# A change to a kernel

A Trainium2 kernel in Tile. Each change is traced through the code before it is run; then its result is given, and at the end why.

## The reference

~~~python
import jax, jax.numpy as jnp
from jax import lax
import numpy as np
D_MODEL = 2048
BATCH = 1
SEQ = 256
DEPTH = 2
CHUNK = 64
N_MIXERS = 2
EPS = 1e-6
GLA_HEADS = 4
GLA_DK = D_MODEL // 2
GLA_DV = D_MODEL
GLA_DK_HEAD = GLA_DK // GLA_HEADS
GLA_DV_HEAD = GLA_DV // GLA_HEADS
GLA_GATE_RANK = 16
GLA_TAU = 16.0
GLA_IN = 2 * GLA_DK + 2 * GLA_DV + GLA_GATE_RANK
SGU_WIDTH = D_MODEL
SGU_BLOCK = 128
SGU_GROUPS = 8
SGU_GROUP_DIM = SGU_WIDTH // SGU_GROUPS
SGU_IN = 3 * SGU_WIDTH
N_GLA_LAYERS = (DEPTH + 1) // 2
N_SGU_LAYERS = DEPTH // 2
kernel_name = "hybrid_gla_sgu_sandwich_trunk"
def rmsnorm(x, gain):
    xf = x.astype(jnp.float32)
    y = xf * lax.rsqrt(jnp.mean(xf * xf, axis=-1, keepdims=True) + EPS)
    return (y * gain.astype(jnp.float32)).astype(x.dtype)
def gla_mixer(h, w_in, w_gate2, b_gate, o_gain, w_out):
    B, S, _ = h.shape
    nc = S // CHUNK
    proj = h @ w_in
    q, k, v, g, glr = jnp.split(
        proj, [GLA_DK, 2 * GLA_DK, 2 * GLA_DK + GLA_DV, 2 * GLA_DK + 2 * GLA_DV], axis=-1)
    log_a = jax.nn.log_sigmoid((glr @ w_gate2 + b_gate).astype(jnp.float32)) / GLA_TAU
    def to_chunks(t, dh):
        return t.astype(jnp.float32).reshape(B, nc, CHUNK, GLA_HEADS, dh).transpose(1, 0, 3, 2, 4)
    qc = to_chunks(q, GLA_DK_HEAD) * (GLA_DK_HEAD ** -0.5)
    kc = to_chunks(k, GLA_DK_HEAD)
    vc = to_chunks(v, GLA_DV_HEAD)
    la = to_chunks(log_a, GLA_DK_HEAD)
    bcum = jnp.cumsum(la, axis=3)
    b_end = bcum[:, :, :, -1:, :]
    k_dec = kc * jnp.exp(b_end - bcum)
    decay = jnp.exp(b_end[:, :, :, 0, :])
    def step(state, xs):
        q_i, k_i, v_i, d_i = xs
        state = state * d_i[..., None] + jnp.einsum('bhck,bhcv->bhkv', k_i, v_i)
        return state, jnp.einsum('bhck,bhkv->bhcv', q_i, state)
    s0 = jnp.zeros((B, GLA_HEADS, GLA_DK_HEAD, GLA_DV_HEAD), jnp.float32)
    _, o = lax.scan(step, s0, (qc, k_dec, vc, decay))
    o = o.transpose(1, 0, 3, 2, 4).reshape(B, S, GLA_HEADS, GLA_DV_HEAD)
    o = o * lax.rsqrt(jnp.mean(o * o, axis=-1, keepdims=True) + EPS)
    o = o.reshape(B, S, GLA_DV) * o_gain.astype(jnp.float32)
    o = o.astype(h.dtype) * jax.nn.silu(g)
    return o @ w_out
def sgu_mixer(h, w_in, ln_gain, ln_bias, w_spatial, b_spatial, w_out):
    B, S, _ = h.shape
    nb = S // SGU_BLOCK
    proj = h @ w_in
    u, v, g = jnp.split(proj, 3, axis=-1)
    u = jax.nn.gelu(u)
    vf = jax.nn.gelu(v).astype(jnp.float32)
    mu = jnp.mean(vf, axis=-1, keepdims=True)
    var = jnp.mean(jnp.square(vf - mu), axis=-1, keepdims=True)
    vn = (vf - mu) * lax.rsqrt(var + EPS) * ln_gain.astype(jnp.float32) + ln_bias.astype(jnp.float32)
    vn = vn.reshape(B, nb, SGU_BLOCK, SGU_GROUPS, SGU_GROUP_DIM)
    pos_chunk = jnp.arange(SGU_BLOCK) // CHUNK
    mask = pos_chunk[:, None] >= pos_chunk[None, :]
    ws = jnp.where(mask[None], w_spatial, 0).astype(jnp.float32)
    vs = jnp.einsum('gij,bnjgd->bnigd', ws, vn) \
        + b_spatial.astype(jnp.float32).T[None, None, :, :, None]
    vs = vs.reshape(B, S, SGU_WIDTH).astype(h.dtype)
    return (u * vs * jax.nn.silu(g)) @ w_out
def setup_inputs(seed: int = 0) -> dict:
    key = jax.random.key(seed)
    ks = jax.random.split(key, 15)
    f32 = jnp.float32
    nrm = lambda k, shape, scale: jax.random.normal(k, shape, f32) * scale
    return {
        "x": nrm(ks[0], (BATCH, SEQ, D_MODEL), 1.0),
        "norm_pre": 1.0 + nrm(ks[1], (DEPTH, D_MODEL), 0.02),
        "norm_post": 1.0 + nrm(ks[2], (DEPTH, D_MODEL), 0.02),
        "gla_w_in": nrm(ks[3], (N_GLA_LAYERS, D_MODEL, GLA_IN), D_MODEL ** -0.5),
        "gla_w_gate2": nrm(ks[4], (N_GLA_LAYERS, GLA_GATE_RANK, GLA_DK), GLA_GATE_RANK ** -0.5),
        "gla_b_gate": nrm(ks[5], (N_GLA_LAYERS, GLA_DK), 0.1),
        "gla_o_gain": 1.0 + nrm(ks[6], (N_GLA_LAYERS, GLA_DV), 0.02),
        "gla_w_out": nrm(ks[7], (N_GLA_LAYERS, GLA_DV, D_MODEL), GLA_DV ** -0.5),
        "sgu_w_in": nrm(ks[8], (N_SGU_LAYERS, D_MODEL, SGU_IN), D_MODEL ** -0.5),
        "sgu_ln_gain": 1.0 + nrm(ks[9], (N_SGU_LAYERS, SGU_WIDTH), 0.02),
        "sgu_ln_bias": nrm(ks[10], (N_SGU_LAYERS, SGU_WIDTH), 0.02),
        "sgu_w_spatial": nrm(ks[11], (N_SGU_LAYERS, SGU_GROUPS, SGU_BLOCK, SGU_BLOCK), SGU_BLOCK ** -0.5),
        "sgu_b_spatial": 1.0 + nrm(ks[12], (N_SGU_LAYERS, SGU_GROUPS, SGU_BLOCK), 0.1),
        "sgu_w_out": nrm(ks[13], (N_SGU_LAYERS, SGU_WIDTH, D_MODEL), SGU_WIDTH ** -0.5),
    }
def reference(x, norm_pre, norm_post, gla_w_in, gla_w_gate2, gla_b_gate, gla_o_gain,
              gla_w_out, sgu_w_in, sgu_ln_gain, sgu_ln_bias, sgu_w_spatial, sgu_b_spatial,
              sgu_w_out):
    for i in range(DEPTH):
        h = rmsnorm(x, norm_pre[i])
        j = i // N_MIXERS
        if i % N_MIXERS == 0:
            y = gla_mixer(h, gla_w_in[j], gla_w_gate2[j], gla_b_gate[j], gla_o_gain[j], gla_w_out[j])
        else:
            y = sgu_mixer(h, sgu_w_in[j], sgu_ln_gain[j], sgu_ln_bias[j], sgu_w_spatial[j],
                          sgu_b_spatial[j], sgu_w_out[j])
        x = x + rmsnorm(y, norm_post[i])
    return x
_drawn_inputs = setup_inputs
def setup_inputs(seed=0):
    import zlib
    import numpy as np
    out = dict(_drawn_inputs(seed))
    spreads = {}
    factors = {}
    for name, (base, spread) in spreads.items():
        noise = np.random.default_rng([zlib.crc32(name.encode()), seed]).standard_normal(out[name].shape)
        drawn = base * np.exp(spread * noise) if base else spread * noise
        out[name] = __import__('jax').numpy.asarray(drawn.astype(out[name].dtype))
    for name, factor in factors.items():
        out[name] = (out[name] * factor).astype(out[name].dtype)
    return out
~~~

## The kernel

This version passes the check below.

~~~python
from contextlib import ExitStack
import concourse.bass as bass
import concourse.tile as tile
from concourse import mybir
from concourse.masks import make_identity
from concourse._compat import with_exitstack
F32 = mybir.dt.float32
F32R = mybir.dt.float32r
BF16 = mybir.dt.bfloat16
AF = mybir.ActivationFunctionType
ALU = mybir.AluOpType
PSUM = bass.MemoryType.PSUM
P = 128
EPS = 1e-6
CHUNK = 64
HEADS = 4
RANK = 16
TAU = 16.0
GROUPS = 8
KC = 2
LAG = 4
AHEAD = 4
WARM = 16
SLOTS = 22
RAWS = 4
SPLITS = 6
@with_exitstack
def trunk(
    ctx: ExitStack,
    tc: tile.TileContext,
    x: bass.AP,
    norm_pre: bass.AP,
    norm_post: bass.AP,
    gla_w_in: bass.AP,
    gla_w_gate2: bass.AP,
    gla_b_gate: bass.AP,
    gla_o_gain: bass.AP,
    gla_w_out: bass.AP,
    sgu_w_in: bass.AP,
    sgu_ln_gain: bass.AP,
    sgu_ln_bias: bass.AP,
    sgu_w_spatial: bass.AP,
    sgu_b_spatial: bass.AP,
    sgu_w_out: bass.AP,
    out: bass.AP,
):
    nc = tc.nc
    D = x.shape[2]
    KT = D // P
    NT = x.shape[1] // P
    DK = D // 2
    NJ = DK // P
    JH = NJ // HEADS
    DV = D // HEADS
    GD = D // GROUPS
    xf = x[0]
    of = out[0]
    C = CHUNK
    S4 = [P, 4, NT * P]
    const = ctx.enter_context(tc.tile_pool(name="const", bufs=1))
    slots = ctx.enter_context(tc.tile_pool(name="slots", bufs=SLOTS))
    wraw = ctx.enter_context(tc.tile_pool(name="wraw", bufs=RAWS))
    wsp = ctx.enter_context(tc.tile_pool(name="wsp", bufs=SPLITS))
    gains = ctx.enter_context(tc.tile_pool(name="gains", bufs=3))
    work = ctx.enter_context(tc.tile_pool(name="work", bufs=5))
    stat = ctx.enter_context(tc.tile_pool(name="stat", bufs=1))
    acc = ctx.enter_context(tc.tile_pool(name="acc", bufs=4, space=PSUM))
    tps = ctx.enter_context(tc.tile_pool(name="tps", bufs=2, space=PSUM))
    aux = ctx.enter_context(tc.tile_pool(name="aux", bufs=2, space=PSUM))
    def small(name, n=1):
        return stat.tile([P, n], F32, name=name, tag=name)
    def slot(shape, dtype, name):
        return slots.tile(shape, dtype, name=name, tag="slot")
    def w512(name, dtype=F32):
        return work.tile([P, 512], dtype, name=name, tag="w512")
    def load(parts, c):
        w = sum(n for _, _, n in parts)
        raw = wraw.tile([P, KC, w], F32, name="raw", tag="raw")
        at = 0
        for src, c0, n in parts:
            nc.sync.dma_start(
                raw[:, :, at : at + n],
                src[c * KC * P : (c + 1) * KC * P, c0 : c0 + n].rearrange("(a p) n -> p a n", p=P),
            )
            at += n
        return raw
    def split(raw):
        shape = [P, KC, raw.shape[2]]
        hi = wsp.tile(shape, F32R, name="whi", tag="whi")
        lo = wsp.tile(shape, F32R, name="wlo", tag="wlo")
        nc.scalar.copy(hi, raw)
        nc.vector.tensor_tensor(lo, raw, hi.bitcast(F32), op=ALU.subtract)
        return hi, lo
    NS = KT // KC
    class Stream:
        def __init__(self, groups, boundaries):
            self.groups = groups
            self.steps = [(g, c) for g in range(len(groups)) for c in range(NS)]
            self.raw, self.split, self.ps, self.live = {}, {}, {}, []
            n = len(self.steps)
            self.order = []
            i = 0
            turns = [b * NS + d for b in boundaries for d in (-LAG, 0) if b * NS + d < n]
            while i < n:
                m = LAG if i in turns else 1
                self.order += [(i + d, t) for t in range(NT) for d in range(m)]
                i += m
        def load(self, i):
            if i < len(self.steps) and i not in self.raw:
                g, c = self.steps[i]
                self.raw[i] = load(self.groups[g]["parts"], c)
        def fetch(self, i):
            if i < len(self.steps) and i not in self.split:
                self.load(i)
                self.split[i] = split(self.raw[i])
        def start(self, gen):
            if gen is not None:
                self.live.append([0, gen])
        def advance(self):
            for e in list(self.live):
                if e[0] > 0:
                    e[0] -= 1
                    continue
                try:
                    e[0] = (next(e[1]) or 1) - 1
                except StopIteration:
                    self.live.remove(e)
        def part(self, i, t):
            g, c = self.steps[i]
            grp = self.groups[g]
            w = sum(n for _, _, n in grp["parts"])
            if c == 0:
                self.ps[g, t] = acc.tile([P, 512], F32, name="acc", tag="acc")
            pt = self.ps[g, t][:, :w]
            ah, al = grp["lhs"]()
            sl = slice(t * P, (t + 1) * P)
            wh, wl = self.split[i]
            for k in range(KC):
                kt = c * KC + k
                xh, xl = ah[kt // 4][:, kt % 4, sl], al[kt // 4][:, kt % 4, sl]
                nc.tensor.matmul(pt, xh, wh[:, k, :], start=kt == 0, stop=False)
                nc.tensor.matmul(pt, xh, wl[:, k, :], start=False, stop=False)
                nc.tensor.matmul(pt, xl, wh[:, k, :], start=False, stop=kt == KT - 1)
            if t == 0 and c == 2 and "pre" in grp:
                self.start(grp["pre"]())
            if c == NS - 1:
                self.start(grp["done"](t, pt))
        def run(self):
            freed, at = 0, 0
            for i, t in self.order:
                self.part(i, t)
                self.advance()
                if t == NT - 1:
                    freed = i + 1
                at = max(at, i)
                for j in range(at + 1, min(at + AHEAD, freed + SPLITS - 1) + 1):
                    self.fetch(j)
            while self.live:
                self.advance()
    def split_T(dst, t, c, tp):
        ah, al = dst
        sl = slice(t * P, (t + 1) * P)
        nc.scalar.copy(ah[c][:, :, sl], tp)
        nc.vector.tensor_tensor(al[c][:, :, sl], tp, ah[c][:, :, sl].bitcast(F32), op=ALU.subtract)
    def transpose4(src):
        tp = tps.tile([P, 4, P], F32, name="tp", tag="tp")
        for k in range(4):
            nc.tensor.transpose(tp[:, k, :], src[:, k * P : (k + 1) * P], ident)
        return tp
    def new_T(name):
        return (
            [slot(S4, F32R, f"{name}h{c}") for c in range(4)],
            [slot(S4, F32R, f"{name}l{c}") for c in range(4)],
        )
    def rstd(sumsq, n, name):
        ms = small(name + "_ms")
        nc.vector.tensor_scalar(ms, sumsq, 1.0 / n, EPS, op0=ALU.mult, op1=ALU.add)
        r = small(name)
        nc.gpsimd.tensor_tensor(r, ms, mhalf, op=ALU.pow)
        return r
    def sumsq(src, dst):
        sq = work.tile([P, 512], BF16, name="sq", tag="sq", bufs=2)
        nc.scalar.activation(sq[:, : src.shape[1]], src, AF.Square, accum_out=dst)
    def row_rstd(src, name):
        ss = small(name + "_ss", 4)
        for c in range(4):
            sumsq(src[:, c * 512 : (c + 1) * 512], ss[:, c : c + 1])
        s1 = small(name + "_s1")
        nc.vector.reduce_sum(s1, ss, axis=mybir.AxisListType.X)
        return rstd(s1, D, name)
    def bcast(vecs, cs):
        g = gains.tile([P, 2, 512], F32, name="gb", tag="gb")
        for i, (v, c) in enumerate(zip(vecs, cs)):
            nc.sync.dma_start(
                g[:, i, :], v[c * 512 : (c + 1) * 512].unsqueeze(0).to_broadcast([P, 512])
            )
        return g
    xs = [const.tile([P, D], F32, name=f"x{t}", tag=f"x{t}") for t in range(NT)]
    vec = const.tile([24, P], F32, name="vec")
    nc.sync.dma_start(vec[0:16], norm_pre[0].rearrange("(a p) -> a p", p=P))
    nc.sync.dma_start(vec[16:24], sgu_b_spatial[0])
    def load_x(c):
        for t in range(NT):
            nc.sync.dma_start(
                xs[t][:, c * 512 : (c + 1) * 512],
                xf[t * P : (t + 1) * P, c * 512 : (c + 1) * 512],
            )
    ident = const.tile([P, P], F32, name="ident")
    make_identity(nc, ident)
    mhalf = const.tile([P, 1], F32, name="mhalf")
    nc.gpsimd.memset(mhalf, -0.5)
    U = const.tile([P, P + 2], F32, name="U")
    nc.gpsimd.memset(U, 0.0)
    for c in range(2):
        r = slice(c * C, (c + 1) * C)
        nc.gpsimd.memset(U[r, r], 1.0 / TAU)
        nc.gpsimd.affine_select(
            out=U[r, r], in_=U[r, r], pattern=[[-1, C]], compare_op=ALU.is_gt,
            fill=0.0, base=0, channel_multiplier=1,
        )
        nc.gpsimd.memset(U[r, P + c : P + c + 1], 1.0 / TAU)
    vecT = const.tile([P, 24], F32, name="vecT")
    gpre0 = vecT[:, 0:16]
    bsp = vecT[:, 16:24]
    hT = new_T("hT")
    def make_hT(c):
        for t in range(NT):
            tp = transpose4(xs[t][:, c * 512 : (c + 1) * 512])
            tmp = w512("ttmp").rearrange("p (a b) -> p a b", b=P)
            nc.vector.tensor_tensor(
                tmp, tp, gpre0[:, c * 4 : c * 4 + 4].unsqueeze(2).to_broadcast([P, 4, P]), op=ALU.mult
            )
            split_T(hT, t, c, tmp)
    W = gla_w_in[0]
    q0, k0, v0, g0, l0 = 0, DK, 2 * DK, 2 * DK + D, 2 * DK + 2 * D
    groups = []
    q, k, la, ek, kd, k2, qT = ([None] * 2 for _ in range(7))
    st = {}
    r0 = [None] * NT
    def q_done(i):
        def f(t, ps):
            if t == 0:
                q[i] = slot([P, NT, 512], F32, f"q{i}")
            if i == 0:
                r0[t] = row_rstd(xs[t], f"r0{t}")
            nc.vector.tensor_scalar(
                q[i][:, t, :], ps, r0[t], float((DK // HEADS) ** -0.5), op0=ALU.mult, op1=ALU.mult
            )
        return f
    for i in range(2):
        groups.append(dict(parts=[(W, q0 + i * 512, 512)], lhs=lambda: hT, done=q_done(i)))
    wg = [None]
    def pre_gate():
        wgr = slot([P, DK], F32, "wgr")
        nc.gpsimd.memset(wgr, 0.0)
        for b in range(4):
            nc.sync.dma_start(wgr[b * 32 : b * 32 + RANK], gla_w_gate2[0])
            nc.sync.dma_start(wgr[b * 32 + RANK : b * 32 + RANK + 1], gla_b_gate)
        wg[0] = slot([P, DK], F32R, "wg")
        yield 8
        nc.scalar.copy(wg[0], wgr)
        for b in (1, 3):
            bs = slice(b * 32, b * 32 + 32)
            nc.vector.tensor_tensor(wg[0][bs], wgr[bs], wg[0][bs].bitcast(F32), op=ALU.subtract)
    groups[1]["pre"] = pre_gate
    G = [const.tile([P, 4, 32], F32, name=f"G{t}", tag=f"G{t}") for t in range(NT)]
    GT = const.tile([P, NT * P], F32R, name="GT")
    for t in range(NT):
        nc.gpsimd.memset(G[t], 0.0)
        nc.gpsimd.memset(G[t][:, 0:2, RANK : RANK + 1], 1.0)
    eS = small("eS", NJ * 4).rearrange("p (j c) -> p j c", c=4)
    dE = small("dE", NJ * 4).rearrange("p (j c) -> p j c", c=4)
    dX = small("dX", NJ * 2).rearrange("p (j c) -> p j c", c=2)
    def gates(t):
        gp = aux.tile([P, 512], F32, name="gp", tag="aux")
        nc.tensor.transpose(gp[:, 0:P], G[t].rearrange("p b n -> p (b n)"), ident)
        nc.vector.tensor_copy(GT[:, t * P : (t + 1) * P], gp[:, 0:P])
        yield 2
        for c in range(2):
            if t == 0:
                la[c] = slot([P, NT, 512], F32, f"la{c}")
                ek[c] = slot(S4, F32, f"ek{c}")
            zp = aux.tile([P, 512], F32, name="zp", tag="aux")
            nc.tensor.matmul(
                zp, GT[:, t * P : (t + 1) * P], wg[0][:, c * 512 : (c + 1) * 512], start=True, stop=True
            )
            za = w512("za")
            nc.scalar.activation(za, zp, AF.Abs)
            nc.scalar.activation(za, za, AF.Exp, scale=-1.0)
            nc.scalar.activation(za, za, AF.Ln, bias=1.0)
            nc.vector.scalar_tensor_tensor(la[c][:, t, :], zp, 0.0, za, op0=ALU.min, op1=ALU.subtract)
        yield 8
        for j0 in range(0, NJ, 2):
            sp = aux.tile([P, 2, P + 2], F32, name="sp", tag="aux")
            for i in range(2):
                j = j0 + i
                nc.tensor.matmul(
                    sp[:, i, :], la[j // 4][:, t, (j % 4) * P : (j % 4 + 1) * P], U, start=True, stop=True
                )
            jl = j0 % 4
            nc.scalar.activation(ek[j0 // 4][:, jl : jl + 2, t * P : (t + 1) * P], sp[:, :, 0:P], AF.Exp)
            nc.vector.tensor_copy(eS[:, j0 : j0 + 2, 2 * t : 2 * t + 2], sp[:, :, P : P + 2])
            yield 1
        nc.scalar.activation(dE[:, :, 2 * t : 2 * t + 2], eS[:, :, 2 * t : 2 * t + 2], AF.Exp)
        if t == 1:
            dS = small("dS", NJ)
            nc.vector.tensor_tensor(dS, eS[:, :, 2], eS[:, :, 3], op=ALU.add)
            nc.vector.tensor_copy(dX[:, :, 0], dE[:, :, 2])
            nc.scalar.activation(dX[:, :, 1], dS, AF.Exp)
    A = [None] * 2
    def keys(t):
        a, b = slice(t * P, t * P + C), slice(t * P + C, (t + 1) * P)
        tt = slice(t * P, (t + 1) * P)
        for c in range(2):
            js = slice(c * 4, c * 4 + 4)
            if t == 0:
                kd[c] = slot(S4, F32, f"kd{c}")
                k2[c] = slot(S4, F32, f"k2{c}")
                qT[c] = slot(S4, F32, f"qT{c}")
                A[c] = [slot([P, 2, 3 * P], F32R, f"A{c}{x}") for x in range(2)]
                for x in range(2):
                    nc.gpsimd.memset(A[c][x].bitcast(F32), 0.0)
            kp = transpose4(k[c][:, t, :])
            nc.vector.tensor_tensor(kd[c][:, :, tt], kp, ek[c][:, :, tt], op=ALU.mult)
            nc.gpsimd.tensor_copy(k2[c][:, :, b], kd[c][:, :, b])
            nc.vector.tensor_tensor(
                k2[c][:, :, a], kd[c][:, :, a],
                dE[:, js, 2 * t + 1 : 2 * t + 2].to_broadcast([P, 4, C]), op=ALU.mult,
            )
            qp = transpose4(q[c][:, t, :])
            nc.scalar.copy(qT[c][:, :, tt], qp)
            yield 1
            if t == 1:
                if c == 0:
                    st["qx"] = slot([P, NJ, P], F32, "qx")
                for e in range(2):
                    es = slice(e * C, (e + 1) * C)
                    nc.vector.tensor_tensor(
                        st["qx"][:, js, es], qT[c][:, :, P + e * C : P + (e + 1) * C],
                        dX[:, js, e : e + 1].to_broadcast([P, 4, C]), op=ALU.mult,
                    )
        if t == 1:
            yield 2
            yield from scores()
    def scores():
        for h in range(HEADS):
            sc = aux.tile([P, 512], F32, name="sc", tag="aux")
            for t in range(NT):
                o = t * P
                for jl in range(JH):
                    j = h * JH + jl
                    c, i = j // 4, j % 4
                    nc.tensor.matmul(
                        sc[0:C, o : o + C], kd[c][:, i, o : o + C], qT[c][:, i, o : o + C],
                        start=jl == 0, stop=jl == JH - 1,
                    )
                for jl in range(JH):
                    j = h * JH + jl
                    c, i = j // 4, j % 4
                    nc.tensor.matmul(
                        sc[:, o + C : o + P], k2[c][:, i, o : o + P], qT[c][:, i, o + C : o + P],
                        start=jl == 0, stop=jl == JH - 1,
                    )
            for jl in range(JH):
                j = h * JH + jl
                nc.tensor.matmul(
                    sc[:, 2 * P : 3 * P], k2[j // 4][:, j % 4, 0:P], st["qx"][:, j, :],
                    start=jl == 0, stop=jl == JH - 1,
                )
            ah, al = (A[h // 2][x][:, h % 2, :] for x in range(2))
            def views(a):
                v = a[:, 0 : 2 * P].rearrange("p (t s) -> p t s", s=P)
                return v[0:C, :, 0:C], v[:, :, C:P], a[:, 2 * P : 3 * P]
            for d, l, s in zip(views(ah), views(al), views(sc)):
                nc.scalar.copy(d, s)
                nc.vector.tensor_tensor(l, s, d.bitcast(F32), op=ALU.subtract)
            yield 1
    kcols = [(0, 336), (336, 344), (680, 344)]
    def k_done(i):
        c0, n = kcols[i]
        def f(t, ps):
            if t == 0 and i == 0:
                k[0] = slot([P, NT, 512], F32, "k0")
            if t == 0 and i == 1:
                k[1] = slot([P, NT, 512], F32, "k1")
            if i == 0:
                gf = small(f"gf{t}", RANK)
                nc.vector.tensor_scalar(gf, ps[:, n:], r0[t], None, op0=ALU.mult)
                ghr = stat.tile([P, RANK], F32R, name=f"ghr{t}", tag=f"ghr{t}")
                nc.vector.tensor_copy(ghr, gf)
                for b in (0, 1):
                    nc.vector.tensor_copy(G[t][:, b, 0:RANK], ghr.bitcast(F32))
                for b in (2, 3):
                    nc.vector.tensor_tensor(G[t][:, b, 0:RANK], gf, ghr.bitcast(F32), op=ALU.subtract)
            for c in range(2):
                a, b = max(c0, c * 512), min(c0 + n, (c + 1) * 512)
                if a < b:
                    nc.vector.tensor_scalar(
                        k[c][:, t, a - c * 512 : b - c * 512], ps[:, a - c0 : b - c0], r0[t], None, op0=ALU.mult
                    )
            yield 3
            if i == 0:
                yield from gates(t)
            if i == 2:
                yield from keys(t)
        return f
    for i, (c0, n) in enumerate(kcols):
        parts = [(W, k0 + c0, n)] + ([(W, l0, RANK)] if i == 0 else [])
        groups.append(dict(parts=parts, lhs=lambda: hT, done=k_done(i)))
    on = [None] * HEADS
    vh, vl = [None] * HEADS, [None] * HEADS
    def v_done(h):
        def f(t, ps):
            if t == 0:
                vh[h] = slot([P, NT, 512], F32R, f"vh{h}")
                vl[h] = slot([P, NT, 512], F32R, f"vl{h}")
                on[h] = slot([P, NT, 512], F32, f"on{h}")
            nc.scalar.activation(vh[h][:, t, :], ps, AF.Copy, scale=r0[t])
            nc.vector.scalar_tensor_tensor(
                vl[h][:, t, :], ps, r0[t], vh[h][:, t, :].bitcast(F32), op0=ALU.mult, op1=ALU.subtract
            )
            yield 4
            op = aux.tile([P, 512], F32, name="op", tag="aux")
            pairs = [(0, 0)] if t == 0 else [(2, 0), (1, 1)]
            ops = []
            for a, s in pairs:
                ah, al = (A[h // 2][x][:, h % 2, a * P : (a + 1) * P] for x in range(2))
                ops += [(ah, vh[h][:, s, :]), (ah, vl[h][:, s, :]), (al, vh[h][:, s, :])]
            for i, (a, b) in enumerate(ops):
                nc.tensor.matmul(op, a, b, start=i == 0, stop=i == len(ops) - 1)
            ss = small(f"oss{h}{t}")
            sumsq(op, ss)
            ro = rstd(ss, DV, f"ro{h}{t}")
            nc.vector.scalar_tensor_tensor(
                on[h][:, t, :], op, ro, st["og"][:, h % 2, :], op0=ALU.mult, op1=ALU.mult
            )
        return f
    def pre_gain(key, vecs, cs):
        def f():
            st[key] = bcast(vecs, cs)
        return f
    for h in range(HEADS):
        grp = dict(parts=[(W, v0 + h * DV, DV)], lhs=lambda: hT, done=v_done(h))
        if h % 2 == 0:
            grp["pre"] = pre_gain("og", [gla_o_gain[0]] * 2, [h, h + 1])
        groups.append(grp)
    def new_T4(key, c, name):
        if key not in st:
            st[key] = ([None] * 4, [None] * 4)
        st[key][0][c] = slot(S4, F32R, f"{name}h{c}")
        st[key][1][c] = slot(S4, F32R, f"{name}l{c}")
    def g_done(h):
        def f(t, ps):
            if t == 0:
                new_T4("ogT", h, "ogT")
            sg = w512("sg")
            nc.scalar.activation(sg, ps, AF.Silu, scale=r0[t])
            nc.vector.tensor_tensor(sg, on[h][:, t, :], sg, op=ALU.mult)
            yield 4
            split_T(st["ogT"], t, h, transpose4(sg))
        return f
    for h in range(HEADS):
        groups.append(dict(parts=[(W, g0 + h * DV, DV)], lhs=lambda: hT, done=g_done(h)))
    def out_groups(key, w_out, gain, name, end):
        yg = [None] * 4
        ss = [small(f"{name}ss{t}", 4) for t in range(NT)]
        def done(c):
            def f(t, ps):
                if t == 0:
                    yg[c] = slot([P, NT, 512], F32, f"{name}g{c}")
                sumsq(ps, ss[t][:, c : c + 1])
                nc.vector.tensor_tensor(yg[c][:, t, :], ps, st[name][:, c % 2, :], op=ALU.mult)
                if c == 3:
                    s1 = small(f"{name}s{t}")
                    nc.vector.reduce_sum(s1, ss[t], axis=mybir.AxisListType.X)
                    yield from end(t, yg, rstd(s1, D, f"{name}r{t}"))
            return f
        gs = [dict(parts=[(w_out, c * 512, 512)], lhs=lambda: st[key], done=done(c)) for c in range(4)]
        for c in (0, 2):
            gs[c]["pre"] = pre_gain(name, [gain] * 2, [c, c + 1])
        return gs
    def add_y(t, c, yg, r):
        cs = slice(c * 512, (c + 1) * 512)
        nc.vector.scalar_tensor_tensor(
            xs[t][:, cs], yg[c][:, t, :], r, xs[t][:, cs], op0=ALU.mult, op1=ALU.add
        )
    r1 = [None] * NT
    def end0(t, yg, r):
        for c in range(4):
            if t == 0:
                new_T4("h2", c, "h2")
            add_y(t, c, yg, r)
            hp = w512("hp")
            eng = nc.vector if c == 0 else nc.gpsimd
            eng.tensor_tensor(
                hp, xs[t][:, c * 512 : (c + 1) * 512], st["gp1", c // 2][:, c % 2, :], op=ALU.mult
            )
            yield 3 if c == 0 else 1
            split_T(st["h2"], t, c, transpose4(hp))
    gs = out_groups("ogT", gla_w_out[0], norm_post[0], "y0", end0)
    def pre_h2():
        for i in range(2):
            st["gp1", i] = bcast([norm_pre[1]] * 2, [2 * i, 2 * i + 1])
    gs[3]["pre"] = pre_h2
    groups += gs
    layer1 = len(groups)
    W2 = sgu_w_in[0]
    vg = [None] * 4
    bst = [small(f"bst{t}", 4 * 6).rearrange("p (c s) -> p c s", s=6) for t in range(NT)]
    wsT = [None] * 2
    def spatial_weights():
        wsr = slot([P, GROUPS, P], F32, "wsr")
        nc.sync.dma_start(wsr, sgu_w_spatial[0].rearrange("g i j -> i g j"))
        for x in range(2):
            wsT[x] = slot([P, GROUPS, P], F32R, f"wsT{x}")
        yield 8
        for c in range(GROUPS // 4):
            gs = slice(c * 4, c * 4 + 4)
            wp = transpose4(wsr[:, gs, :].rearrange("p g j -> p (g j)"))
            nc.scalar.copy(wsT[0][:, gs, :], wp)
            nc.vector.tensor_tensor(wsT[1][:, gs, :], wp, wsT[0][:, gs, :].bitcast(F32), op=ALU.subtract)
            yield 2
        for x in range(2):
            nc.gpsimd.memset(wsT[x][C:P, :, 0:C].bitcast(F32), 0.0)
    def vg_done(c):
        def f(t, ps):
            if t == 0:
                vg[c] = slot([P, NT, 512], F32, f"vg{c}")
            if c == 0:
                r1[t] = row_rstd(xs[t], f"r1{t}")
            nc.scalar.activation(vg[c][:, t, :], ps, AF.Gelu_apprx_tanh, scale=r1[t])
            nc.vector.bn_stats(bst[t][:, c, :], vg[c][:, t, :])
            if c == 3:
                mv = small(f"mv{t}", 2)
                nc.vector.bn_aggr(mv, bst[t].rearrange("p c s -> p (c s)"))
                rv = rstd(mv[:, 1:2], 1.0, f"rv{t}")
                st["ln", t] = mv[:, 0:1], rv
        return f
    for c in range(4):
        groups.append(dict(parts=[(W2, D + c * 512, 512)], lhs=lambda: st["h2"], done=vg_done(c)))
    groups[layer1 + 1]["pre"] = spatial_weights
    u = [None] * 4
    def u_done(c):
        def f(t, ps):
            if t == 0:
                u[c] = slot([P, NT, 512], F32, f"u{c}")
            nc.scalar.activation(u[c][:, t, :], ps, AF.Gelu_apprx_tanh, scale=r1[t])
            a = vg[c][:, t, :]
            mu, rv = st["ln", t]
            nc.vector.tensor_scalar(a, a, mu, rv, op0=ALU.subtract, op1=ALU.mult)
            for i, op in enumerate((ALU.mult, ALU.add)):
                nc.gpsimd.tensor_tensor(a, a, st["lng"][:, i, :], op=op)
        return f
    for c in range(4):
        groups.append(
            dict(
                parts=[(W2, c * 512, 512)], lhs=lambda: st["h2"], done=u_done(c),
                pre=pre_gain("lng", [sgu_ln_gain[0], sgu_ln_bias[0]], [c, c]),
            )
        )
    def sg_done(c):
        def f(t, ps):
            if t == 0:
                new_T4("tT", c, "tT")
            sg = w512("sg2")
            nc.scalar.activation(sg, ps, AF.Silu, scale=r1[t])
            uc = u[c][:, t, :]
            nc.vector.tensor_tensor(uc, uc, sg, op=ALU.mult)
            nh, nl = w512("nh", F32R), w512("nl", F32R)
            nc.scalar.copy(nh, vg[c][:, t, :])
            nc.vector.tensor_tensor(nl, vg[c][:, t, :], nh.bitcast(F32), op=ALU.subtract)
            yield 4
            vp = aux.tile([P, 512], F32, name="vp", tag="aux")
            tt = w512("tt")
            for e in range(2):
                g = 2 * c + e
                es = slice(e * GD, (e + 1) * GD)
                wh, wl = wsT[0][:, g, :], wsT[1][:, g, :]
                nc.tensor.matmul(vp[:, es], wh, nh[:, es], start=True, stop=False)
                nc.tensor.matmul(vp[:, es], wh, nl[:, es], start=False, stop=False)
                nc.tensor.matmul(vp[:, es], wl, nh[:, es], start=False, stop=True)
                nc.vector.scalar_tensor_tensor(
                    tt[:, es], vp[:, es], bsp[:, g : g + 1], uc[:, es], op0=ALU.add, op1=ALU.mult
                )
            yield 3
            split_T(st["tT"], t, c, transpose4(tt))
        return f
    for c in range(4):
        groups.append(dict(parts=[(W2, 2 * D + c * 512, 512)], lhs=lambda: st["h2"], done=sg_done(c)))
    def end1(t, yg, r):
        for c in range(4):
            add_y(t, c, yg, r)
            cs = slice(c * 512, (c + 1) * 512)
            nc.sync.dma_start(of[t * P : (t + 1) * P, cs], xs[t][:, cs])
        return ()
    groups += out_groups("tT", sgu_w_out[0], norm_post[1], "y1", end1)
    s = Stream(groups, [layer1, len(groups)])
    for c in range(4):
        load_x(c)
        s.load(c)
    warm = tps.tile([P, 4, P], F32, name="warm", tag="tp")
    for i in range(WARM):
        nc.tensor.transpose(warm[:, i % 4, :], ident, ident)
    vps = tps.tile([P, 512], F32, name="vps", tag="tp")
    nc.tensor.transpose(vps[:, 0:24], vec, ident[0:24, 0:24])
    nc.vector.tensor_copy(vecT, vps[:, 0:24])
    def hT_rest():
        for c in range(1, 4):
            make_hT(c)
            yield 3
    make_hT(0)
    s.fetch(0)
    s.fetch(1)
    s.start(hT_rest())
    s.run()
_INS = [
    "x", "norm_pre", "norm_post", "gla_w_in", "gla_w_gate2", "gla_b_gate", "gla_o_gain", "gla_w_out",
    "sgu_w_in", "sgu_ln_gain", "sgu_ln_bias", "sgu_w_spatial", "sgu_b_spatial", "sgu_w_out",
]
_OUTS = [((1, 256, 2048), "float32")]
def kernel(**inputs):
    import numpy as _np
    import concourse.bacc as _bacc
    import concourse.tile as _tile
    from concourse import mybir as _mybir
    from concourse.bass_utils import run_bass_kernel_spmd as _run
    nc = _bacc.Bacc("TRN2", target_bir_lowering=False, num_devices=1)
    arrays, args = {}, []
    for name in _INS:
        a = _np.ascontiguousarray(inputs[name])
        arrays[f"in_{name}_dram"] = a
        args.append(nc.dram_tensor(f"in_{name}_dram", a.shape, _mybir.dt.from_np(a.dtype), kind="ExternalInput").ap())
    for i, (shape, dtype) in enumerate(_OUTS):
        dt = _mybir.dt.from_np(_np.dtype(dtype))
        args.append(nc.dram_tensor(f"out_{i}_dram", shape, dt, kind="ExternalOutput").ap())
    with _tile.TileContext(nc) as tc:
        with tc.manual_schedule():
            trunk(tc, *args)
    r = _run(nc, [arrays], core_ids=[0])
    got = tuple(r.results[0][f"out_{i}_dram"] for i in range(len(_OUTS)))
    return got[0]
~~~

## The check

Each version is built for the chip and then run in the instruction-level simulator with its race detector on. The run must end, and the outputs must be finite and agree with the reference within bounds. A version can fail by a data race, a semaphore race, a deadlock, NaN or inf, wrong values, a read of memory that it has not written, or a refusal by the build. The simulator fills memory that was never written with NaN and refuses most reads of bytes that still belong to an earlier tile. Tile gives a tile its slot at its first write; tiles of one tag take their slots in the order in which the code first writes them, while other ready work may be reordered; a deadlock over slots is found when the kernel is built.

## Change 1, to the kernel above

~~~diff
--- before.py
+++ after.py
@@ -21,7 +21,7 @@
 LAG = 4
 AHEAD = 4
 WARM = 16
-SLOTS = 22
+SLOTS = 24
 RAWS = 4
 SPLITS = 6
 @with_exitstack
@@ -271,42 +271,52 @@
     eS = small("eS", NJ * 4).rearrange("p (j c) -> p j c", c=4)
     dE = small("dE", NJ * 4).rearrange("p (j c) -> p j c", c=4)
     dX = small("dX", NJ * 2).rearrange("p (j c) -> p j c", c=2)
-    def gates(t):
-        gp = aux.tile([P, 512], F32, name="gp", tag="aux")
-        nc.tensor.transpose(gp[:, 0:P], G[t].rearrange("p b n -> p (b n)"), ident)
-        nc.vector.tensor_copy(GT[:, t * P : (t + 1) * P], gp[:, 0:P])
-        yield 2
+    def gates():
+        for t in range(NT):
+            gp = aux.tile([P, 512], F32, name="gp", tag="aux")
+            nc.tensor.transpose(gp[:, 0:P], G[t].rearrange("p b n -> p (b n)"), ident)
+            nc.vector.tensor_copy(GT[:, t * P : (t + 1) * P], gp[:, 0:P])
         for c in range(2):
-            if t == 0:
-                la[c] = slot([P, NT, 512], F32, f"la{c}")
-                ek[c] = slot(S4, F32, f"ek{c}")
-            zp = aux.tile([P, 512], F32, name="zp", tag="aux")
-            nc.tensor.matmul(
-                zp, GT[:, t * P : (t + 1) * P], wg[0][:, c * 512 : (c + 1) * 512], start=True, stop=True
-            )
-            za = w512("za")
-            nc.scalar.activation(za, zp, AF.Abs)
-            nc.scalar.activation(za, za, AF.Exp, scale=-1.0)
-            nc.scalar.activation(za, za, AF.Ln, bias=1.0)
-            nc.vector.scalar_tensor_tensor(la[c][:, t, :], zp, 0.0, za, op0=ALU.min, op1=ALU.subtract)
+            la[c] = slot([P, NT, 512], F32, f"la{c}")
+            ek[c] = slot(S4, F32, f"ek{c}")
+        yield 3
+        za = {}
+        for t in range(NT):
+            for c in range(2):
+                zp = aux.tile([P, 512], F32, name="zp", tag="aux")
+                nc.tensor.matmul(
+                    zp, GT[:, t * P : (t + 1) * P], wg[0][:, c * 512 : (c + 1) * 512], start=True, stop=True
+                )
+                za[t, c] = w512("za")
+                nc.scalar.activation(za[t, c], zp, AF.Abs)
+                nc.vector.tensor_scalar(la[c][:, t, :], zp, 0.0, None, op0=ALU.min)
+                yield 1
+        for a in za.values():
+            nc.scalar.activation(a, a, AF.Exp, scale=-1.0)
+        for (t, c), a in za.items():
+            nc.scalar.activation(a, a, AF.Ln, bias=1.0)
+            nc.vector.tensor_tensor(la[c][:, t, :], la[c][:, t, :], a, op=ALU.subtract)
         yield 8
-        for j0 in range(0, NJ, 2):
-            sp = aux.tile([P, 2, P + 2], F32, name="sp", tag="aux")
-            for i in range(2):
-                j = j0 + i
-                nc.tensor.matmul(
-                    sp[:, i, :], la[j // 4][:, t, (j % 4) * P : (j % 4 + 1) * P], U, start=True, stop=True
+        for t in range(NT):
+            for j0 in range(0, NJ, 2):
+                sp = aux.tile([P, 2, P + 2], F32, name="sp", tag="aux")
+                for i in range(2):
+                    j = j0 + i
+                    nc.tensor.matmul(
+                        sp[:, i, :], la[j // 4][:, t, (j % 4) * P : (j % 4 + 1) * P], U,
+                        start=True, stop=True,
+                    )
+                jl = j0 % 4
+                nc.scalar.activation(
+                    ek[j0 // 4][:, jl : jl + 2, t * P : (t + 1) * P], sp[:, :, 0:P], AF.Exp
                 )
-            jl = j0 % 4
-            nc.scalar.activation(ek[j0 // 4][:, jl : jl + 2, t * P : (t + 1) * P], sp[:, :, 0:P], AF.Exp)
-            nc.vector.tensor_copy(eS[:, j0 : j0 + 2, 2 * t : 2 * t + 2], sp[:, :, P : P + 2])
-            yield 1
-        nc.scalar.activation(dE[:, :, 2 * t : 2 * t + 2], eS[:, :, 2 * t : 2 * t + 2], AF.Exp)
-        if t == 1:
-            dS = small("dS", NJ)
-            nc.vector.tensor_tensor(dS, eS[:, :, 2], eS[:, :, 3], op=ALU.add)
-            nc.vector.tensor_copy(dX[:, :, 0], dE[:, :, 2])
-            nc.scalar.activation(dX[:, :, 1], dS, AF.Exp)
+                nc.vector.tensor_copy(eS[:, j0 : j0 + 2, 2 * t : 2 * t + 2], sp[:, :, P : P + 2])
+                yield 1
+        nc.scalar.activation(dE, eS, AF.Exp)
+        dS = small("dS", NJ)
+        nc.vector.tensor_tensor(dS, eS[:, :, 2], eS[:, :, 3], op=ALU.add)
+        nc.vector.tensor_copy(dX[:, :, 0], dE[:, :, 2])
+        nc.scalar.activation(dX[:, :, 1], dS, AF.Exp)
     A = [None] * 2
     def keys(t):
         a, b = slice(t * P, t * P + C), slice(t * P + C, (t + 1) * P)
@@ -327,6 +337,7 @@
                 k2[c][:, :, a], kd[c][:, :, a],
                 dE[:, js, 2 * t + 1 : 2 * t + 2].to_broadcast([P, 4, C]), op=ALU.mult,
             )
+            yield 1
             qp = transpose4(q[c][:, t, :])
             nc.scalar.copy(qT[c][:, :, tt], qp)
             yield 1
@@ -399,8 +410,8 @@
                         k[c][:, t, a - c * 512 : b - c * 512], ps[:, a - c0 : b - c0], r0[t], None, op0=ALU.mult
                     )
             yield 3
-            if i == 0:
-                yield from gates(t)
+            if i == 0 and t == 1:
+                yield from gates()
             if i == 2:
                 yield from keys(t)
         return f
@@ -461,7 +472,7 @@
         return f
     for h in range(HEADS):
         groups.append(dict(parts=[(W, g0 + h * DV, DV)], lhs=lambda: hT, done=g_done(h)))
-    def out_groups(key, w_out, gain, name, end):
+    def out_groups(key, w_out, gain, name, end, extra=None):
         yg = [None] * 4
         ss = [small(f"{name}ss{t}", 4) for t in range(NT)]
         def done(c):
@@ -469,6 +480,8 @@
                 if t == 0:
                     yg[c] = slot([P, NT, 512], F32, f"{name}g{c}")
                 sumsq(ps, ss[t][:, c : c + 1])
+                if extra is not None:
+                    extra(t, c, ps)
                 nc.vector.tensor_tensor(yg[c][:, t, :], ps, st[name][:, c % 2, :], op=ALU.mult)
                 if c == 3:
                     s1 = small(f"{name}s{t}")
@@ -485,23 +498,45 @@
             xs[t][:, cs], yg[c][:, t, :], r, xs[t][:, cs], op0=ALU.mult, op1=ALU.add
         )
     r1 = [None] * NT
+    yp, xp = [None] * 4, [None] * 4
+    def extra0(t, c, ps):
+        gp = st["gp", c // 2][:, c % 2, :]
+        if t == 0:
+            yp[c] = slot([P, NT, 512], F32, f"yp{c}")
+            xp[c] = slot([P, NT, 512], F32, f"xp{c}")
+        nc.vector.tensor_tensor(yp[c][:, t, :], ps, st["gq", c // 2][:, c % 2, :], op=ALU.mult)
+        nc.gpsimd.tensor_tensor(xp[c][:, t, :], xs[t][:, c * 512 : (c + 1) * 512], gp, op=ALU.mult)
     def end0(t, yg, r):
+        hp = {}
+        def add(c):
+            if t == 0:
+                new_T4("h2", c, "h2")
+            hp[c] = w512("hp")
+            nc.vector.scalar_tensor_tensor(
+                hp[c], yp[c][:, t, :], r, xp[c][:, t, :], op0=ALU.mult, op1=ALU.add
+            )
+        add(0)
+        add(1)
         for c in range(4):
-            if t == 0:
-                new_T4("h2", c, "h2")
+            yield 3 if c == 0 else 1
+            split_T(st["h2"], t, c, transpose4(hp[c]))
+            if c < 2:
+                add(c + 2)
+        yield 8
+        for c in range(4):
             add_y(t, c, yg, r)
-            hp = w512("hp")
-            eng = nc.vector if c == 0 else nc.gpsimd
-            eng.tensor_tensor(
-                hp, xs[t][:, c * 512 : (c + 1) * 512], st["gp1", c // 2][:, c % 2, :], op=ALU.mult
-            )
-            yield 3 if c == 0 else 1
-            split_T(st["h2"], t, c, transpose4(hp))
-    gs = out_groups("ogT", gla_w_out[0], norm_post[0], "y0", end0)
-    def pre_h2():
-        for i in range(2):
-            st["gp1", i] = bcast([norm_pre[1]] * 2, [2 * i, 2 * i + 1])
-    gs[3]["pre"] = pre_h2
+            yield 1
+    gs = out_groups("ogT", gla_w_out[0], norm_post[0], "y0", end0, extra0)
+    def pre_y0(i):
+        def f():
+            st["y0"] = bcast([norm_post[0]] * 2, [2 * i, 2 * i + 1])
+            st["gp", i] = bcast([norm_pre[1]] * 2, [2 * i, 2 * i + 1])
+            yield 6
+            st["gq", i] = gains.tile([P, 2, 512], F32, name="gq", tag="gb")
+            nc.gpsimd.tensor_tensor(st["gq", i], st["y0"], st["gp", i], op=ALU.mult)
+        return f
+    for i in range(2):
+        gs[2 * i]["pre"] = pre_y0(i)
     groups += gs
     layer1 = len(groups)
     W2 = sgu_w_in[0]
@@ -569,7 +604,7 @@
             nh, nl = w512("nh", F32R), w512("nl", F32R)
             nc.scalar.copy(nh, vg[c][:, t, :])
             nc.vector.tensor_tensor(nl, vg[c][:, t, :], nh.bitcast(F32), op=ALU.subtract)
-            yield 4
+            yield 6
             vp = aux.tile([P, 512], F32, name="vp", tag="aux")
             tt = w512("tt")
             for e in range(2):
@@ -579,6 +614,9 @@
                 nc.tensor.matmul(vp[:, es], wh, nh[:, es], start=True, stop=False)
                 nc.tensor.matmul(vp[:, es], wh, nl[:, es], start=False, stop=False)
                 nc.tensor.matmul(vp[:, es], wl, nh[:, es], start=False, stop=True)
+            for e in range(2):
+                g = 2 * c + e
+                es = slice(e * GD, (e + 1) * GD)
                 nc.vector.scalar_tensor_tensor(
                     tt[:, es], vp[:, es], bsp[:, g : g + 1], uc[:, es], op0=ALU.add, op1=ALU.mult
                 )
~~~

### Trace

1. The hunks in order.
 - `SLOTS` 22 to 24: tag "slot", 4096 bytes each.
 - `gates()` now runs once for both row tiles: tags aux, w512 (`za`), and `la`, `ek`, `eS`, `dE`, `dX`.
 - `keys`: an added `yield 1`.
 - `k_done`: gates start at `i == 0 and t == 1`.
 - `out_groups`: an `extra` hook before the `yg` write.
 - `extra0`: new slot tiles `yp`, `xp`.
 - `end0`: `hp` comes from `yp`, `r`, `xp`; `add_y` moves behind `yield 8`.
 - `pre_y0`: `y0`, `gp`, `gq` on tag gb.
 - `sg_done`: `yield 6`, and the vector reads of `vp` follow both matmul groups.

2. Space. In bytes per partition: slots 98304, wraw 16384, wsp 49152, gains 12288, work 10240 + 2048. The const pool holds xs 16384, vec 512, ident 512, U 544, vecT 96, G 1024, GT 1024, mhalf 32. That makes 208544. The stat pool, padded to 32 bytes a tile, is about 2784, giving 211328. The Trainium skill's SBUF page gives about 208 KiB usable, 212992. It fits with about 1.6 KiB left.

3. Gates. Does `za` exhaust w512? Four are held against five buffers; `make_hT` has finished its `ttmp` tiles and no other w512 user runs until `g_done`. Each `zp` is read by Abs and by the min before its aux slot returns. The arithmetic min(z,0) − ln(1+exp(−|z|)) is unchanged. `dE` over all four columns follows both `eS` loops. Counting an advance per `part`, with k group 0's (7,t1) as 0, the waits 3, 3, 4, 8 and 8 end near 26. `keys` for t=0 begins at 30 + 3. `dE` is written first, so this closes.

4. Keys slots. hT 8, q 2, k 2, ek 2, kd 2, k2 2, qT 2, A 4 make 24, exactly the pool. `qx` is first written at t=1, c=0, after `k[0]` and `ek[0]` have had their last reads. `la` and `wg` are done by then. There is no cycle.

5. Tag gb, three buffers. `y0`, `gp`, `gq` of half 0 take all three; both `og` tiles have had their last reads in `v_done(3)`. Half 1 starts at group 2's c=2, after `done(1)` for t=1 has read half 0. Is `gq` bound before `extra0` reads it? `yield 6` from (2,t0) resumes at (5,t0), and the done runs at 7. Closed. `gs[0]` and `gs[2]` both have their old pre replaced, so `st["y0"]` has one writer per half.

6. Slots in the out groups. ogT 8 plus yg, yp, xp 12 make 20. h2's chunk 0 is first written after ogT chunks 0 to 2 have had their last matmul, so at most 20 are held through h2's eight. No cycle. Operands are legal: the gpsimd multiplies touch only SBUF, and the vector multiply has one PSUM input.

7. `hp`. yp·r + xp equals norm_pre·(y·norm_post·r + x), the intended product. Two `hp` per row tile, four in all, fit five buffers.

8. Does h2 exist before layer 1's matmuls read it? Let advance 0 follow part (7,t0) of out group 3. By `turns`, (4..7,t1) are 1 to 4, layer 1's (0..3,t0) are 5 to 8, (0..3,t1) are 9 to 12, then (4,t0) 13, (4,t1) 14, up to (7,t0) 19 and (7,t1) 20. `end0` for t=0 splits chunks at 3, 4, 5, 6; for t=1, started at 4, at 7, 8, 9, 10. Part 5 reads chunk 0 (t0), part 7 chunk 1, part 9 chunk 0 (t1), part 13 chunk 2. All are written earlier.

9. Who else reads what the moved `add_y` writes? `vg_done(0)` has `r1[t] = row_rstd(xs[t], f"r1{t}")`, which squares all four chunks of `xs[t]`. In the old `end0`, `add_y` preceded each split, so all were done by advance 10. Now for t=0, chunk 3's split at 6 is followed by `yield 8`, so `e[0] = 7`, counted down at 7 to 13. `add_y` runs at 14, 15, 16, 17. `vg_done(0)` for t=0 comes at part 19. Row tile 0 closes.

10. Row tile 1. Its last split is at 10, so after `yield 8` the four `add_y` calls run at 18, 19, 20, 21. `vg_done(0)` for t=1 is called at part (7,t1), number 20. Is it deferred to `advance()`? `f` in `vg_done` contains no yield, so it is a plain function executed inside `part`, before advance 20. At that moment only chunks 0 and 1 of `xs[1]` have been updated.

11. Does dependency tracking fix it? Tile orders by the accesses in the order the code makes them. The row sum of squares is traced before `add_y` of chunks 2 and 3, so those later writes wait on the reads. There is no race, only an old value. `xs[1]` chunks 2 and 3 hold x without the layer 0 output, finite and written.

12. Size. x has mean square near 1 and the normalised y adds about 1, so updated chunks have about 2. The mean becomes (2+2+1+1)/4 = 1.5 rather than 2, and `r1[1]` is about 15% too large for all 128 rows. It scales the inputs of Gelu for v and u, and of Silu for g. The layer norm and final RMS norm cancel a pure scale but not the changed shape of those nonlinear functions. The outputs of rows 128 to 255 move by a few per cent, far above the hi/lo split precision this kernel keeps.

13. `sg_done`. `yield 6` plus `yield 3` puts the last tT chunk at advances 9 and 10 after (7,t0); the out group reads chunk 3 from 14. Reordering the vector reads after both matmul groups leaves disjoint columns and finished groups. nh and nl of both tiles plus one temporary make at most five. Closed.

14. Weighing: space, slots, gains and PSUM close. One fault remains, fixed by the generator counts and so present on every schedule: `r1[1]` is taken from a half-updated residual. The forecast is finite but wrong values.

Verdict before the run: it gives wrong values (chance of passing: 5 in 100).

### Result

The version gave wrong values.

~~~text
output 0 (1, 256, 2048): relative error 2.214e-02 (under 2e-2 is asked for); farthest at (0, 230, 557): 2.4482643604278564 for 2.137935161590576
~~~

## Trying a fix

Step 10 found this. The error 2.214e-02 against 2e-2, farthest at row 230, fits it: that row belongs to row tile 1, whose `r1[1]` used stale chunks. All four `add_y` calls must be traced by advance 19; shortening the wait in `end0` also serves row tile 0.

~~~diff
--- before.py
+++ after.py
@@ -523,5 +523,5 @@
             if c < 2:
                 add(c + 2)
-        yield 8
+        yield 5
         for c in range(4):
             add_y(t, c, yg, r)
~~~

With `yield 5` the `add_y` calls of row tile 1 run at advances 15 to 18, before part 20; those of row tile 0 run at 11 to 14, before part 19. Both sums of squares then see the complete residual. No tile, byte or slot is added, and `yg` is released no later. The earlier run reached a numeric comparison, so only a small value error elsewhere could remain hidden. Chance of passing: 95 in 100.

The patched version passed the check.

The run confirms that `yield 5` cures the fault: the residual is complete before `row_rstd` reads it. The patched version was not run on a chip. "so only a small value error elsewhere could remain hidden" is false: the failing run did not test the `add_y` calls at the advances where the patch places them. The patch gives up three advances of delay. `v_done` has a similar narrow margin, reading `st["og"]` after `yield 4`, one advance before its replacement.

## Why change 1 failed

A read issued before a write sees the old value; Tile then makes the write wait, which keeps the wrong order. Here the order comes from `part` calling `vg_done` at once while `end0` counts its `yield` values down in `advance()`. Before the change, each `add_y` stood ahead of its chunk's split. A chip would compute the same wrong scale, since the later `add_y` writes wait on these reads.

The trace in hindsight. The forecast was right, and step 10 decided it.

Step 3 is false in "`keys` for t=0 begins at 30 + 3": k group 2's (7,t0) is part 31, so it resumes at 34; `dE`, at 26, still precedes it. Step 5 is false in "both `og` tiles have had their last reads in `v_done(3)`": the first tile's last reader is `v_done(1)`. Step 7's "Two `hp` per row tile, four in all" holds only for the tiles live at once: each row tile writes four, eight in all.

The result was only just over the bound, so a looser one would have let this fault through.

To carry over. When a change moves a generator's write or delays it with a larger or added `yield`, count advances for every row tile up to each later reader of that buffer, including plain callbacks that run inside `part` before `advance()`.
